# A change to a kernel

A Trainium2 kernel in raw Bass. Each change is traced through the code before it is run; then its result is given, and at the end why.

## The inputs

From the reference program:

~~~python
D_MODEL = 1024
BATCH = 1
SEQ = 256
DEPTH = 2
PLE_DIM = 256
EPS = 1e-6
CHUNK = 64
ROPE_THETA = 10000.0
RET_HEADS = 4
RET_DK = 128
RET_DV = 256
RET_QK = RET_HEADS * RET_DK
RET_V = RET_HEADS * RET_DV
GDN_HEADS = 8
GDN_DK = 128
GDN_DV = 128
GDN_QK = GDN_HEADS * GDN_DK
GDN_V = GDN_HEADS * GDN_DV
GDN_CONV_DIM = 2 * GDN_QK + GDN_V
CONV_WIDTH = 4
D_FF = 2816
N_EXPERTS = 8
TOP_K = 2
D_FF_EXPERT = 1408
N_DENSE = (DEPTH + 1) // 2
N_MOE = DEPTH // 2
OFF_RQ = RET_QK
OFF_RK = OFF_RQ + RET_QK
OFF_RV = OFF_RK + RET_V
OFF_RG = OFF_RV + RET_V
OFF_GQKV = OFF_RG + GDN_CONV_DIM
OFF_GZ = OFF_GQKV + GDN_V
OFF_GA = OFF_GZ + GDN_HEADS
OFF_GB = OFF_GA + GDN_HEADS
OFF_MG_RET = OFF_GB + D_MODEL
D_IN = OFF_MG_RET + D_MODEL
SPLIT_IDX = (OFF_RQ, OFF_RK, OFF_RV, OFF_RG, OFF_GQKV, OFF_GZ, OFF_GA, OFF_GB, OFF_MG_RET)
N_MIXERS = 2
N_A_LAYERS = (DEPTH + 1) // 2
N_B_LAYERS = DEPTH // 2
HG_EXPAND = 128
HG_HEADS = D_MODEL // HG_EXPAND
HG_KDIM = HG_EXPAND
HG_CHUNK = 32
def setup_inputs(seed=0):
    out = dict(first_inputs(seed))
    for name, value in second_inputs(seed + 1).items():
        if name != "x":
            out[name + "_2"] = value
    return out
def setup_inputs(seed=0):
    import zlib
    import numpy as np
    out = dict(_drawn_inputs(seed))
    spreads = {}
    factors = {'norm_ple': 8.0}
    for name, (base, spread) in spreads.items():
        noise = np.random.default_rng([zlib.crc32(name.encode()), seed]).standard_normal(out[name].shape)
        drawn = base * np.exp(spread * noise) if base else spread * noise
        out[name] = jnp.asarray(drawn.astype(out[name].dtype))
    for name, factor in factors.items():
        out[name] = (out[name] * factor).astype(out[name].dtype)
    return out
~~~

## The kernel

This version passes the check below. Parts that the changes do not touch are left out, as marked.

~~~python
from contextlib import ExitStack
import numpy as np
import concourse.bass as bass
from concourse import mybir
F32 = mybir.dt.float32
U32 = mybir.dt.uint32
I32 = mybir.dt.int32
ALU = mybir.AluOpType
ACT = mybir.ActivationFunctionType
AX = mybir.AxisListType.X
P = 128
T = 256
TT = T // P
D = 1024
KT = D // P
# ... lines 16 to 19 left out
HALF = 4
# ... lines 21 to 23 left out
GROUPS = (4, 4, 3)
# ... lines 25 to 29 left out
R = 6
SLOT = 2048
# ... lines 32 to 57 left out
    half = 64
# ... lines 59 to 100 left out
def build(nc, columns, ins, out, unit_freed):
    ctx = ExitStack()
    with ctx:
        def sb(name, shape, dt=F32):
            return ctx.enter_context(nc.sbuf_tensor(name, shape, dt))
        sems = []
        def sem(name):
            sems.append(ctx.enter_context(nc.semaphore(name)))
            return sems[-1]
        NCOL, NFIRST = ins["small"].shape[1], columns["first"][0]
        small = sb("small", [P, NCOL])
        ring = sb("ring", [P, R, SLOT])
        h = sb("h", [P, KT, T])
        xn = sb("xn", [P, TT, D])
        uT = sb("uT", [P, KT, T])
# ... lines 116 to 118 left out
        ps = [ctx.enter_context(nc.psum_tensor(f"ps{i}", [P, 1024], F32)) for i in range(4)]
# ... lines 120 to 122 left out
        def area(k0, n, **shape):
            v = work[:, int(k0 * 1024):int(k0 * 1024) + n]
            return v
# ... lines 126 to 146 left out
        small_in, rest_in, x_in, pos_in = sem("small_in"), sem("rest_in"), sem("x_in"), sem("pos_in")
        crow_in = sem("crow_in")
        slab_in = [sem(f"slab_in{i}") for i in range(R)]
        slab_used = sem("slab_used")
        psum_full = sem("psum_full")
        act_step, dve_step, pool_step = sem("act_step"), sem("dve_step"), sem("pool_step")
        h_new, u_raw, plg_raw, rb_out = sem("h_new"), sem("u_raw"), sem("plg_raw"), sem("rb_out")
        sq_done, sq_sum, ms_done, rstd_done = sem("sq_done"), sem("sq_sum"), sem("ms_done"), sem("rstd_done")
        diag_done, y_part = sem("diag_done"), sem("y_part")
        u_ready, u_mul, u_shift = sem("u_ready"), sem("u_mul"), sem("u_shift")
        nat_ready, t_by_dve, t_by_act = sem("nat_ready"), sem("t_by_dve"), sem("t_by_act")
        rope_in, rope_cos, rope_out = sem("rope_in"), sem("rope_cos"), sem("rope_out")
        rope_tab = sem("rope_tab")
        ret_v, ret_g, ret_s, ret_var, ret_rs = (sem(n) for n in ("ret_v", "ret_g", "ret_s", "ret_var", "ret_rs"))
        conv_in, conv_acc, conv_out, gz_out = sem("conv_in"), sem("conv_acc"), sem("conv_out"), sem("gz_out")
        ab_x, ab_abs, ab_soft, ab_bc, g_ready = sem("ab_x"), sem("ab_abs"), sem("ab_soft"), sem("ab_bc"), sem("g_ready")
        sq_out, nrm_root, qk_norm = sem("sq_out"), sem("nrm_root"), sem("qk_norm")
        v_beta, dec_arg, dec_exp, dec_mask, kb_out, a_out = (
            sem(n) for n in ("v_beta", "dec_arg", "dec_exp", "dec_mask", "kb_out", "a_out"))
        c_out, x_out, m_out, u_out, r_out = (sem(n) for n in ("c_out", "x_out", "m_out", "u_out", "r_out"))
        hn_sq, hn_ms, hn_rs = sem("hn_sq"), sem("hn_ms"), sem("hn_rs")
        sig_out, merged_out, gdn_lo = sem("sig_out"), sem("merged_out"), sem("gdn_lo")
        silu_out, hid_out, gate_b = sem("silu_out"), sem("hid_out"), sem("gate_b")
        rt_l, rt_nm, rt_e, rt_m, rt_idx, rt_sel = (sem(n) for n in ("rt_l", "rt_nm", "rt_e", "rt_m", "rt_idx", "rt_sel"))
        rows_out, pick_act, pick_dve, put_act, put_dve, rows_act, rows_dve, put_done = (
            sem(n) for n in ("rows_out", "pick_act", "pick_dve", "put_act", "put_dve", "rows_act", "rows_dve", "put_done"))
        cond_out, mod_out, y_out = sem("cond_out"), sem("mod_out"), sem("y_out")
        ada_in, ada_sum = [sem(f"ada_in{i}") for i in range(4)], sem("ada_sum")
        hg_q, hg_f, hg_lb, hg_ff, hg_ln, hg_b, hg_exp, hg_mul, hg_nat, hg_a, hg_s, hg_lo = (
            sem(n) for n in ("hg_q", "hg_f", "hg_lb", "hg_ff", "hg_ln", "hg_b", "hg_exp", "hg_mul", "hg_nat", "hg_a", "hg_s", "hg_lo"))
        at_v, at_s, at_p, at_t, at_o, at_lse, at_lo, at_part = (
            sem(n) for n in ("at_v", "at_s", "at_p", "at_t", "at_o", "at_lse", "at_lo", "at_part"))
        y_zero, gate_row, ple_out, plg_out, hg_v, hg_gt, tab_sin = (
            sem(n) for n in ("y_zero", "gate_row", "ple_out", "plg_out", "hg_v", "hg_gt", "tab_sin"))
# ... lines 181 to 186 stand in the diff
            sem(n) for n in ("q_phase", "q_snap", "q_sum", "q_out", "tq_ready"))
        out_done = sem("out_done")
        block = ctx.enter_context(nc.Block())
        T_ORDER = []
        S_ORDER = []
# ... lines 192 to 201 left out
        def turned(name):
            return T_ORDER.index(name) + 1
        slabs = []
        def slab_list():
            def wide(name, w, k0, n, c0, c):
                slabs.append((name, w[k0:k0 + n * P, c0:c0 + c].rearrange("(k p) c -> p k c", p=P), n, c))
# ... lines 208 to 218 left out
            def ffn(name, e_count):
                slabs.append((name, None, e_count, 0))
            for l in range(DEPTH):
# ... lines 222 to 229 left out
                for j in range(2):
                    linear(f"mgret{l}", w, OFF_MR + j * 512, 512)
                    linear(f"brret{l}", ins["w_br_ret"][l], j * 512, 512)
                linear(f"mggdn{l}", w, OFF_MG, D)
# ... lines 234 to 304 left out
        slot_of, pair_before, holds = {}, {}, {}
# ... lines 306 to 310 left out
        slab_n = [0]
# ... lines 312 to 316 left out
        def tick(s_, by=1):
            ticks[id(s_)] = ticks.get(id(s_), 0) + by
            last[0] = (s_, ticks[id(s_)])
            if s_ is psum_full:
                full_at[current[0]] = last[0]
            return s_
        def take_unit(pe, name, slot=None, held=True):
            if slot is None:
                slot = next_slot[0] % ring_pairs[0]
                next_slot[0] = slot + 1
            slot_of[name], pair_before[name] = slot, holds.get(slot)
            holds[slot] = current[0] = name
            if held and pair_before[name] in freed:
                k_, v_ = freed[pair_before[name]]
                pe.wait_ge(by_name[k_], v_)
            return ps[slot]
        def filled(name):
            full_at[name] = last[0]
        def full(eng, name):
            eng.wait_ge(*full_at[name])
            return ps[slot_of[name]]
        def free(name):
            freed_now[name] = (name_of[id(last[0][0])], last[0][1])
# ... lines 340 to 343 left out
        def dstep(dve, i_):
            steps["dve"] += 1
            i_.then_inc(tick(dve_step), 1)
            dve.wait_ge(dve_step, steps["dve"])
# ... lines 348 to 359 left out
        extra = [0]
        raw_used = {}
        def linear_t(pe, slab, unit, src=uT, first=None, early=False, between=None, ready=None):
# ... lines 363 to 376 left out
        def linear_t_tile(pe, acc, w, half, m, src, first=None):
            for k in range(4):
                if first is not None:
                    u_wait(pe, first, half * 4 + k)
                mm = pe.matmul(acc[:, m * T:(m + 1) * T], w[:, k, m * P:(m + 1) * P],
                               src[:, half * 4 + k, :], start=(half == 0 and k == 0 and m % 2 == 0),
                               stop=(half == 1 and k == 3), skip_group_check=True)
            return mm
        def linear_n(pe, slab, unit, src=uT, halves=2):
# ... lines 386 to 394 left out
        def slab_wait(eng, m):
            eng.wait_ge(slab_in[m % R], 16 * (m // R + 1))
        quad_no, quad_at = {}, {}
        Q_PHASES, Q_SNAPS = 6, 4
        tq = [xn.rearrange("p t d -> p (t d)")[:, 512 * i:512 * (i + 1)].rearrange("p (k t) -> p k t", t=P) for i in range(4)]
        def token_blocks(src):
            return [[src[:, 4 * a:4 * a + 4, t * P:(t + 1) * P] for t in range(TT)] for a in range(2)]
# ... lines 402 to 404 left out
        def quad_phases_pe(pe, slab, natural, src=uT, sums=tq, sums_ready=None, first=None, s1=None, before_last=None,
                           slots=None):
            Q = quad_no[slab] = len(quad_no)
# ... lines 408 to 418 left out
            T1, T2, T3, T4 = sums
# ... lines 420 to 483 left out
        def quad_snaps(act, slab, snaps, which=("P4", "P1", "P5", "P6")):
            Q = quad_no[slab]
# ... lines 486 to 488 left out
            where = {"P4": (0, u1[:, 512:1024]), "P1": (1, u0[:, 0:512]), "P5": (2, u1[:, 0:512]), "P6": (3, u0[:, 0:512])}
# ... lines 490 to 494 left out
        def quad_sums_dve(dve, slab, part):
            Q = quad_no[slab]
            at, _, _, s1, _ = quad_at[slab]
            A22, A11, A21, A12 = (ring[:, at[q] % R, :] for q in ("A22", "A11", "A21", "A12"))
# ... lines 499 to 517 left out
        def quad_add_dve(dve, slab, which, snaps, dst):
            Q = quad_no[slab]
# ... lines 520 to 522 left out
            if type(dst) is list:
                i, t = int(which[0]) - 1, int(which[1]) - 1
                out_, f = dst[i][:, :, t * P:(t + 1) * P], lambda x: x.rearrange("p (m t) -> p m t", t=P)
            elif dst.shape[1] == KT:
                i, t = int(which[0]) - 1, int(which[1]) - 1
                out_, f = dst[:, 4 * i:4 * i + 4, t * P:(t + 1) * P], lambda x: x.rearrange("p (m t) -> p m t", t=P)
            else:
                i, t = int(which[0]) - 1, int(which[1]) - 1
                out_, f = dst[:, t, i * 512:(i + 1) * 512], lambda x: x
# ... lines 532 to 552 left out
        def token_quad_dve(dve, name, src=uT, sums=tq):
            (B11, B12), (B21, B22) = token_blocks(src)
            T1, T2, T3, T4 = sums
# ... lines 556 to 605 left out
        def sum_pe(pe, name):
            n, sqb = SQ_ORDER.index(name), squares(name)
            acc = take_unit(pe, f"st{name}")
            if name in DIRECT or name == "final":
                for i, (a, b) in list(enumerate(PARTS))[name in DIRECT:]:
                    pe.wait_ge(sq_done, 4 * n + i + 1)
                    for k in range(a, b):
                        for t in range(TT):
                            if name == "final":
                                out_, by = acc[:, 2 * t:2 * t + 2], gsq[:, k, :]
                            else:
                                out_, by = acc[:, t:t + 1], ones[:, 0:1]
                            mm = pe.matmul(out_, sqb[:, k, t * P:(t + 1) * P], by, start=(k == PARTS[name in DIRECT][0] and t == 0),
                                           stop=(k == KT - 1), skip_group_check=True)
                if name in DIRECT:
                    pe.wait_ge(sq_sum, SUMMED.index(name) + 1)
                    for t in range(TT):
                        mm = pe.matmul(acc[:, t:t + 1], sq_acc[:, t * P:(t + 1) * P], ones[:, 0:1], start=False, stop=True,
                                       skip_group_check=True)
# ... lines 625 to 636 left out
            for t in range(TT):
                pe.matmul(acc[:, t:t + 1], sq_acc[:, t * P:(t + 1) * P], ones[:, 0:1], start=(t == 0), stop=False,
                          skip_group_check=True)
            pe.wait_ge(sq_done, 4 * n + 4)
            for t in range(TT):
                mm = pe.matmul(acc[:, t:t + 1], sqb[:, 7, t * P:(t + 1) * P], ones[:, 0:1], start=False, stop=True,
                               skip_group_check=True)
# ... lines 644 to 680 left out
        def halves_pe(pe, name, src, lo_ready, lo_n, slab, unit, dst, early=False):
# ... lines 682 to 715 left out
        def turn_dve(dve, name, dst, gain, shift=None, same=False):
# ... lines 717 to 726 left out
        def turn_act(act, name, dst, gain, shift=None, same=False):
# ... lines 728 to 755 left out
        def raw_dve(dve, name, k0, k1):
# ... lines 757 to 759 left out
            for k in range(k0, k1):
                dve.tensor_scalar(uT[:, k, :], h[:, k, :], gain[:, k:k + 1], None, ALU.mult).then_inc(tick(u_raw), 1)
# ... lines 762 to 764 left out
        def keep_dve(dve, name):
            dve.tensor_copy(rbs, full(dve, f"rb{name}")[:, 0:T]).then_inc(tick(rb_out), 1)
            free(f"rb{name}")
            dve.wait_ge(rb_out, RAW_ORDER.index(name) + 1)
            dve.wait_ge(u_raw, KT * (RAW_ORDER.index(name) + 1))
        def rescale_dve(dve, k0, k1):
            for k in range(k0, k1):
                dve.tensor_tensor(uT[:, k, :], uT[:, k, :], rbs, ALU.mult).then_inc(tick(u_ready), 1)
# ... lines 773 to 790 left out
        def rope_pool(pool, n, dst, cos, ready=None):
# ... lines 792 to 794 left out
        def rope_dve(dve, n, dst, sin, half, scale=None, ready=None):
# ... lines 796 to 806 left out
            if scale is not None:
                dstep(dve, i_)
                d4 = dst.rearrange("p (a t) -> p a t", a=4)
# ... lines 810 to 818 left out
        oT = xn.rearrange("p t d -> p (t d)").rearrange("p (k t) -> p k t", t=T)
# ... lines 820 to 838 left out
        sg = [area(k, 1024) for k in (25, 25, 8, 10)]
# ... lines 840 to 882 left out
        def decay_pe(pe, l, slot):
            acc = take_unit(pe, f"ab{l}", slot)
            wab = col(f"wab{l}").rearrange("p (k c) -> p k c", c=16)
            for t in range(TT):
                for k in range(KT):
                    mm = pe.matmul(acc[:, t * 16:(t + 1) * 16], uT[:, k, t * P:(t + 1) * P], wab[:, k, :],
                                   start=(k == 0), stop=(k == KT - 1))
            mm.then_inc(tick(psum_full), 1)
        def mixer_tail_pe(pe, l):
            linear_t(pe, f"gqkv{l}", f"gqkv{l}1")
            s = [(slot_of[f"gqkv{l}1"] + 1 + i) % 4 for i in range(4)]
            for what, phase in quad_phases_pe(pe, f"gk{l}", False, slots=(s[0], s[1])):
                phase()
                if what == "P1":
                    norm_sum_pe(pe, l, 0, s[2])
                if what == "P6":
                    norm_sum_pe(pe, l, 1, s[3])
            for what, phase in quad_phases_pe(pe, f"gv{l}", False, slots=(s[2], s[3])):
                phase()
                if what == "P5":
                    norm_sum_pe(pe, l, 2, s[0])
            for what, phase in quad_phases_pe(pe, f"gz{l}", True, slots=(s[0], s[1])):
                phase()
                if what == "P4":
                    decay_pe(pe, l, s[3])
                if what == "P5":
# ... lines 909 to 924 left out
            next_slot[0], ring_pairs[0] = 0, 3
            for half in range(2):
                solve_pe(pe, l, half)
            next_slot[0], ring_pairs[0] = 0, 4
            halves_pe(pe, f"ogdn{l}", o_gdn, gdn_lo, l + 1, f"brgdn{l}", f"brgdn{l}", oT)
# ... lines 930 to 950 stand in the diff
        def solve_pe(pe, l, half):
            def spread(n):
                i = l * GH + n
                pe.wait_ge(ab_bc, i + 1)
                acc = take_unit(pe, f"sp{l}{n}")
# ... lines 956 to 964 left out
                k, q = cv[:, 8 + n, :], cv[:, n, :]
                pe.matmul(acc[:, 0:T], k[:, 0:P], kb[n % 2], start=True, stop=True)
                pe.matmul(acc[:, T:384], k[:, P:T], kb[n % 2][:, P:T], start=True, stop=True)
                pe.matmul(acc[:, 512:768], k[:, 0:P], q, start=True, stop=True)
                pe.matmul(acc[:, 768:896], k[:, P:T], q[:, P:T], start=True, stop=True).then_inc(tick(psum_full), 1)
# ... lines 970 to 984 stand in the diff
            for i in range(8):
                mm = pe.transpose(acc[:, i * P:(i + 1) * P], XT[:, i, :], ident)
            mm.then_inc(tick(psum_full), 1)
            for lev in range(1, 7):
                pe.wait_ge(c_out, 7 * s + lev + 1)
                pe.wait_ge(x_out, 13 * s + 2 * lev)
                acc = take_unit(pe, f"m{lev}{l}{half}")
# ... lines 992 to 998 stand in the diff
                    for i in range(8):
                        mm = pe.matmul(acc[:, i * P:(i + 1) * P], XT[:, i, :], MS[:, i, :], start=True, stop=True)
                    mm.then_inc(tick(psum_full), 1)
                acc = take_unit(pe, f"q{lev}{l}{half}")
# ... lines 1003 to 1009 stand in the diff
                mm = pe.matmul(acc[:, i * P:(i + 1) * P], XT[:, i, :], vb[:, 0, (h0 + i) * P:(h0 + i + 1) * P],
                               start=True, stop=True)
            mm.then_inc(tick(psum_full), 1)
            pe.wait_ge(u_out, 2 * s + 1)
            acc = take_unit(pe, f"r{l}{half}")
            for i in range(HALF):
# ... lines 1016 to 1019 left out
            for i in range(HALF):
                mm = pe.matmul(acc[:, i * P:(i + 1) * P], XT[:, HALF + i, :], vb[:, 1, (h0 + i) * P:(h0 + i + 1) * P],
# ... lines 1022 to 1025 left out
            for i in range(HALF):
# ... lines 1027 to 1032 left out
        def mixer_act(act, l):
# ... lines 1034 to 1042 left out
            for j in range(2):
# ... lines 1044 to 1047 left out
                act.activation(cin[j % 2][:, :, 3:259], acc[:, :].rearrange("p (a t) -> p a t", a=4), ACT.Copy).then_inc(tick(conv_in), 1)
# ... lines 1049 to 1054 left out
            quad_snaps(act, gk, conv_snaps, ("P4", "P1"))
# ... lines 1056 to 1058 left out
            quad_snaps(act, gk, conv_snaps, ("P5", "P6"))
# ... lines 1060 to 1062 left out
            quad_snaps(act, gv, conv_snaps, ("P4", "P1"))
            conv_silu(act, l, 2)
            square_act(act, l, 2)
            quad_snaps(act, gv, conv_snaps, ("P5", "P6"))
# ... lines 1067 to 1071 left out
            quad_snaps(act, gz, conv_snaps, ("P4",))
            act.activation(nea, col(f"alog{l}"), ACT.Exp).then_inc(tick(ab_abs), 1)
            quad_snaps(act, gz, conv_snaps, ("P1",))
# ... lines 1075 to 1080 left out
            act.activation(gbeta[:, :, 2:4], acc[:, 0:32].rearrange("p (t c) -> p c t", t=TT)[:, 8:16, :], ACT.Sigmoid).then_inc(tick(ab_soft), 1)
            quad_snaps(act, gz, conv_snaps, ("P5", "P6"))
# ... lines 1083 to 1085 left out
            act.activation(o_gdn, o_gdn, ACT.Silu).then_inc(tick(gz_out), 1)
            turn_act(act, f"oret{l}", oT, col(f"ret_gn{l}"))
            for half in range(2):
                s = 2 * l + half
                for n in range(half * HALF, half * HALF + HALF):
# ... lines 1091 to 1105 stand in the diff
                    i_ = act.activation(u, full(act, unit)[:, 0:512], ACT.Copy)
                    i_.then_inc(tick(u_out), 1)
                    free(unit)
                act.activation(hsqr, full(act, f"o{l}{half}")[:, :], ACT.Square).then_inc(tick(hn_sq), 1)
# ... lines 1110 to 1120 stand in the diff
                i_ = act.activation(cacc[j % 2][:, a, :], src[:, a, :], ACT.Copy,
                                    scale=w[:, (4 * j + a) * 4 + 3:(4 * j + a) * 4 + 4])
            return i_
        def conv_tap_act(act, l, j, slab):
            n = 6 * l + j
            act.wait_ge(conv_acc, n - 1)
            act.wait_ge(conv_out, n - 1)
            act.wait_ge(q_out, 4 * quad_no[slab] + 2 * (j % 2) + 2)
# ... lines 1129 to 1146 left out
        def mixer_dve(dve, l):
# ... lines 1148 to 1152 left out
            for half in range(2):
                dve.wait_ge(slab_used, raw_used[f"mix{l}"] - 1 + half)
# ... lines 1155 to 1162 left out
            for which in ("11", "12", "21"):
                quad_add_dve(dve, f"rv{l}", which, snap_buffers(8), v_ret)
            quad_add_dve(dve, f"rv{l}", "22", snap_buffers(8), v_ret)
            dve.wait_ge(q_out, 4 * (quad_no[f"rv{l}"] + 1))
# ... lines 1167 to 1285 left out
            if l == 0:
                dve.wait_ge(merged_out, 4)
# ... lines 1288 to 1290 left out
        def merge_dve(dve, l, br, j):
            unit = f"br{br}{l}{j}"
            i = 4 * l + 2 * (br == "gdn") + j
            acc = full(dve, unit)
            dve.wait_ge(sig_out, i + 1)
            if i:
                dve.wait_ge(merged_out, i)
            m = merged[:, 4 * j:4 * j + 4, :].rearrange("p k t -> p (k t)")
            gate = sg[2 * (br == "gdn") + j]
            if br == "ret":
                dve.tensor_tensor(m, acc[:, :], gate, ALU.mult).then_inc(tick(merged_out), 1)
                free(unit)
            else:
                dstep(dve, dve.tensor_tensor(btmp, acc[:, :], gate, ALU.mult))
                free(unit)
                dve.tensor_tensor(m, m, btmp, ALU.add).then_inc(tick(merged_out), 1)
        def add_h(dve, units, following):
            for i, (a, b) in enumerate(PARTS):
                unit = units[a // 4]
                if i == 1:
                    dve.wait_ge(*bank_at[unit])
                    acc = ps[slot_of[unit]]
# ... lines 1313 to 1327 left out
        def solve_dve(dve, l, half):
            s = 2 * l + half
            h0 = half * HALF
            def decay(n):
                unit = f"sp{l}{n}"
                acc = full(dve, unit)
                d = dec[n % 2]
                dve.tensor_scalar(d[:, 0:T], acc[:, 0:T], gcn[:, n:n + 1], 0.0, ALU.subtract, ALU.min)
# ... lines 1336 to 1352 stand in the diff
            dve.tensor_tensor(XT, idb, CT, ALU.subtract).then_inc(tick(x_out), 1)
            unit = f"x0{l}{half}"
# ... lines 1355 to 1360 stand in the diff
                    unit = f"p{lev}{l}{half}"
                    acc = full(dve, unit)
# ... lines 1363 to 1375 stand in the diff
            i_ = dve.tensor_tensor(v, v, acc[:, 0:512], ALU.subtract)
            i_.then_inc(tick(r_out), 1)
            free(unit)
            o = o_gdn[:, :, half * 512:(half + 1) * 512].rearrange("p t (n c) -> p t n c", c=P)
            if half == 0:
# ... lines 1381 to 1383 left out
        def head_norm_dve(dve, n, unit, gated, hsqr):
# ... lines 1385 to 1393 left out
            src = hsqr.rearrange("p (t n c) -> p t n c", n=4, c=P) if len(gated.shape) == 4 else hsqr.rearrange("p (n c) -> p n c", c=P)
            dstep(dve, dve.tensor_tensor(gated, gated, src, ALU.mult))
# ... lines 1396 to 1401 left out
        def mixer_pool(pool, l):
# ... lines 1403 to 1416 left out
            for half in range(2):
                s = 2 * l + half
                h0 = half * HALF
                for n in range(h0, h0 + HALF):
# ... lines 1421 to 1428 left out
                pool.wait_ge(a_out, 2 * (l * GH + h0 + HALF))
                for lev in range(7):
                    if lev == 1:
                        pool.wait_ge(x_out, 13 * s + 1)
                    if lev >= 2:
                        pool.wait_ge(m_out, 6 * s + lev - 1)
                    m = col(f"mg{lev}").unsqueeze(1).broadcast_to([P, HALF, P])
                    pool.tensor_tensor(CT[:, 0:HALF, :], AT[:, :, 0:P], m, ALU.mult)
                    pool.tensor_tensor(CT[:, HALF:8, :], AT[:, :, T:384], m, ALU.mult).then_inc(tick(c_out), 1)
# ... lines 1438 to 1471 left out
        def quad_up_pe(pe, name, e, g):
# ... lines 1473 to 1478 left out
            T1, T2, T3, T4 = token_sums(name)
            S1, S2, S3, S4 = (s_[:, 0:4 * w].rearrange("p (k c) -> p k c", c=w) for s_ in w_sums)
            first = e + g == 0
            def product(acc, weights, x, start, u0=None, freed_slabs=0):
                for m in range(n):
                    for k in range(4):
# ... lines 1485 to 1488 left out
                        if freed_slabs and m == 0 and k == 0:
                            mm.then_inc(tick(slab_used, freed_slabs), freed_slabs)
                mm.then_inc(tick(up_phase), 1)
            for what in quad_order(name, e, g):
                if what == "P1":
                    if not first:
                        pe.wait_ge(quad_out, QUADS * G - 1)
                    slab_wait(pe, at["g0"])
                    product(a, slab_view(at["g0"], w), lo[0], True, 0 if first else None)
                elif what == "P2":
                    slab_wait(pe, at["g1"])
                    product(b, slab_view(at["g1"], w), hi[0], True, 4 if first else None)
                elif what == "P4":
                    if first:
                        pe.wait_ge(t_sum, 1 + [f for f, _ in FFNS].index(name))
                    slab_wait(pe, at["u1"])
# ... lines 1505 to 1519 left out
        def quad_up_act(act, name, e, g):
# ... lines 1521 to 1527 left out
            for dst, acc, what in ((p1, a, "P1"), (p4, d, "P4"), (u2, a, "P6"), (p5, c, "P5")):
                act.wait_ge(up_phase, C_PHASES * G + order.index(what) + 1)
                act.activation(dst[:, 0:n], acc[:, 0:n], ACT.Copy).then_inc(tick(snap_out), 1)
            act.wait_ge(quad_out, QUADS * G + 3)
            act.activation(sil[:, 0:2 * n], sil[:, 0:2 * n], ACT.Silu).then_inc(tick(silu_out), 1)
        def sums_dve(dve, name, e, g, part):
# ... lines 1534 to 1536 left out
            A11, A21, A22, A12 = (ring[:, at[q] % R, 0:n] for q in ("g0", "u0", "u1", "g1"))
            if part == 0:
                if e + g:
                    dve.wait_ge(up_phase, C_PHASES * (G - 1) + 5)
                slab_wait(dve, at["u0"])
                slab_wait(dve, at["u1"])
                dstep(dve, dve.tensor_tensor(S1, A21, A22, ALU.add))
                slab_wait(dve, at["g0"])
                dve.tensor_tensor(S2, S1, A11, ALU.subtract).then_inc(tick(w_sum), 1)
# ... lines 1546 to 1552 left out
        def token_sums_dve(dve, name, which):
            lo = [uT[:, 0:4, t * P:(t + 1) * P] for t in range(TT)]
            hi = [uT[:, 4:8, t * P:(t + 1) * P] for t in range(TT)]
            T1, T2, T3, T4 = token_sums(name)
# ... lines 1557 to 1596 left out
        def quad_loop_dve(dve, name, e_count):
            groups = [(e, g) for e in range(e_count) for g in range(3)]
            for i, (e, g) in enumerate(groups):
                following = groups[i + 1] if i + 1 < len(groups) else None
                early = following is not None and e + g == 0
# ... lines 1602 to 1638 left out
        def down_banks(name):
            gate, up, y0, y1 = ffn_at[name][1]
            return {"P1": gate[:, 0:512], "P2": gate[:, 512:D], "P3": up[:, 0:512], "P4": y0[:, 0:512], "P5": y0[:, 512:D],
                    "P6": y1[:, 0:512], "P7": y1[:, 512:D]}
        def dense_down_pe(pe, name):
# ... lines 1644 to 1647 left out
            def product(what, i):
                A11, A12, A21, A22 = down_weights(name, i)
                (B11, B12), (B21, B22) = down_tokens(i)
                T1, T2, T3, T4 = down_t(i)
                S1, S2, S3, S4 = down_s(i)
                w, x_ = {"P1": (A11, B11), "P2": (A12, B21), "P3": (S4, B22), "P4": (A22, T4), "P5": (S1, T1),
# ... lines 1654 to 1779 left out
        def down_tokens_dve(dve, name, i):
            (B11, B12), (B21, B22) = down_tokens(i)
            T1, T2, T3, T4 = down_t(i)
# ... lines 1783 to 1793 left out
        def down_sums_dve(dve, name, i):
            A11, A12, A21, A22 = down_weights(name, i)
# ... lines 1796 to 1806 left out
        def down_out_dve(dve, name):
# ... lines 1808 to 1810 left out
            dst = h if into else y_of
# ... lines 1812 to 1817 left out
            dve.tensor_tensor(y11, y11 if into else y_snap, banks["P2"], ALU.add).then_inc(tick(out_sem), 1)
            free(f"{name}gate")
            dve.wait_ge(down_phase, down_at(name, "both", "P6"))
            dstep(dve, dve.tensor_tensor(y_w, y_snap, banks["P6"], ALU.add))
            dve.wait_ge(down_phase, down_at(name, "both", "P5"))
            dstep(dve, dve.tensor_tensor(y_u4, y_w, banks["P5"], ALU.add))
# ... lines 1824 to 1827 left out
            dve.tensor_tensor(y_v, y_w, banks["P4"], ALU.subtract).then_inc(tick(y_mix), 1)
# ... lines 1829 to 1833 left out
            dve.tensor_tensor(y12, y12 if into else y_u4, banks["P3"], ALU.add).then_inc(tick(out_sem), 1)
# ... lines 1835 to 1838 left out
            dve.tensor_tensor(y21, y21 if into else y_v, banks["P7"], ALU.add).then_inc(tick(out_sem), 1)
            dve.tensor_tensor(y22, y22 if into else y_u4, banks["P7"], ALU.add).then_inc(tick(out_sem), 1)
# ... lines 1841 to 2169 left out
        def ple_act(act, l):
# ... lines 2171 to 2174 left out
            def gate(i):
                a, b = PARTS[i]
                unit = f"plg{l}{a // 4}"
                if i == 0:
                    act.wait_ge(plg_raw, l + 1)
                    part = flat8(plg)[:, a * T:b * T]
                    act.activation(part, part, ACT.Sigmoid).then_inc(tick(plg_out), 1)
                    return
                if i == 1:
                    act.wait_ge(*bank_at[unit])
                    acc = ps[slot_of[unit]]
                else:
                    acc = full(act, unit)
                act.activation(flat8(plg)[:, a * T:b * T], acc[:, (a % 4) * T:(a % 4 + b - a) * T], ACT.Sigmoid).then_inc(tick(plg_out), 1)
                if i == 3:
                    free(unit)
# ... lines 2191 to 2349 left out
        S = [area(k, 1024).rearrange("p (n c) -> p n c", c=P) for k in (20, 2, 3, 4, 5, 14, 15, 21)]
# ... lines 2351 to 2572 left out
        def attention_order():
# ... lines 2574 to 2578 left out
            beside = {0: {"P1": "s1", "P2": "t0", "P6": "s2 t1", "P3": "o0", "P7": "s3"},
# ... lines 2580 to 2675 left out
        def attn_dve(dve):
# ... lines 2677 to 2726 left out
            for what, g, j, p in AT_SEQ:
                if what == "ph":
                    slab, dst = f"at{g}{j}", av[g] if j == 2 else rope_pair
# ... lines 2730 to 2767 left out
                elif what == "o":
# ... lines 2769 to 2774 left out
                    src = acc[:, :].rearrange("p (t n c) -> p t n c", t=TT, c=P)[:, :, 0:2, :]
                    dst = ao[g][:, :, j * 256:(j + 1) * 256].rearrange("p t (n c) -> p t n c", c=P)
# ... lines 2777 to 2870 left out
        def ffn_load(sp, e, slot, piece, gate, up, down):
            what, a, b = piece
            if what == "d":
                dst = ring[:, slot, 0:b * D].rearrange("p (k c) -> p k c", c=D)
                src = down(e, a * P, b * P).rearrange("a (k p) c -> p (a k) c", p=P)
            else:
                w = GROUPS[a] * P
                dst = ring[:, slot, 0:4 * w].rearrange("p (k c) -> p k c", c=w)
                src = (gate if what == "g" else up)(e, b * 512, sum(GROUPS[:a]) * P, w)
                src = src.rearrange("a (k p) c -> p (a k) c", p=P)
# ... lines 2881 to 2893 left out
        def _(sp):
            sp.dma_start(flat8(h), ins["x"]).then_inc(x_in, 16)
            n = 0
            for name, src, kt, c in slabs[:slab_n[0]]:
                if src is not None:
# ... lines 2899 to 2902 left out
                    dst = ring[:, n % R, 0:kt * c].rearrange("p (k c) -> p k c", c=c)
# ... lines 2904 to 2906 left out
                gate, up, down = ffn_weights(name)
# ... lines 2908 to 2961 left out
~~~

## The check

Each version is built for the chip and then run in the instruction-level simulator with its race detector on. The run must end, and the outputs must be finite and agree with the reference within bounds. A version can fail by a data race, a semaphore race, a deadlock, NaN or inf, wrong values, a read of memory that it has not written, or a refusal by the build. The simulator fills memory that was never written with NaN and refuses most reads of bytes that still belong to an earlier tile.

## Change 1, to the kernel above

~~~diff
--- before.py
+++ after.py
@@ -181,6 +181,7 @@
         up_phase, snap_out, quad_out, w_sum, t_sum = (
             sem(n) for n in ("up_phase", "snap_out", "quad_out", "w_sum", "t_sum"))
         gsq_done = sem("gsq_done")
+        gate_tq_ready = sem("gate_tq_ready")
         down_phase, d_tok, d_sum, y_copy, y_mix, y_new = (
             sem(n) for n in ("down_phase", "d_tok", "d_sum", "y_copy", "y_mix", "y_new"))
         q_phase, q_snap, q_sum, q_out, tq_ready = (
@@ -930,21 +931,131 @@
             for j in range(2):
                 linear_t(pe, f"wo{l}", f"wo{l}{j}", merged, early=bool(j),
                          ready=lambda half: pe.wait_ge(merged_out, 4 * l + 3 + half))
-        BESIDE = (("mgret", 0), ("brret", 0), ("mgret", 1), ("brret", 1), ("mggdn", 0), ("mggdn", 1))
         beside_slab = [None]
-        def beside_pe(pe, l, i):
-            name, j = BESIDE[i // 8]
+        gate_tq = [area(4 + 0.5 * i, 512).rearrange("p (k t) -> p k t", t=P) for i in range(4)]
+        gate_snap = {"P1": area(13.5, 256), "P4": area(13.75, 256), "P5": area(17.5, 256), "P6": area(17.75, 256)}
+        GATE_PHASES = ("P1", "P4", "P2", "P5", "P6", "P3", "P7")
+        gate_slab = {}
+        def gate_weights(unit):
+            s = [ring[:, (gate_slab[unit] + h) % R, :].rearrange("p (k c) -> p k c", c=512) for h in range(2)]
+            return {f"A{i + 1}{h + 1}": s[h][:, :, i * 256:(i + 1) * 256] for i in range(2) for h in range(2)}
+        def gate_sums(unit):
+            acc = ps[slot_of[unit]]
+            return {q: acc[:, 256 * i:256 * (i + 1)] for i, q in enumerate("abcd")}
+        def gate_phase_pe(pe, l, name, j, what):
+            unit = f"{name}{l}{j}"
+            if what == "P1":
+                quad_no[unit] = len(quad_no)
+                assert all(slabs[slab_n[0] + h][0] == f"{name}{l}" for h in range(2))
+                gate_slab[unit] = slab_n[0] + extra[0]
+                slab_n[0] += 2
+                take_unit(pe, unit, 3)
+            Q, A, acc = quad_no[unit], gate_weights(unit), gate_sums(unit)
+            (B11, B12), (B21, B22) = token_blocks(uT)
+            T1, T2, T3, T4 = gate_tq
+            if what == "P1":
+                slab_wait(pe, gate_slab[unit])
+                w, x_, to, start = A["A11"], B11, acc["a"], True
+            elif what == "P4":
+                slab_wait(pe, gate_slab[unit] + 1)
+                pe.wait_ge(gate_tq_ready, l + 1)
+                w, x_, to, start = A["A22"], T4, acc["d"], True
+            elif what == "P2":
+                w, x_, to, start = A["A12"], B21, acc["b"], False
+            elif what == "P5":
+                pe.wait_ge(q_sum, 4 * Q + 1)
+                w, x_, to, start = A["A22"], T1, acc["c"], False
+            elif what == "P6":
+                pe.wait_ge(q_sum, 4 * Q + 3)
+                pe.wait_ge(q_snap, 4 * Q + 1)
+                w, x_, to, start = A["A11"], T2, acc["a"], False
+            elif what == "P3":
+                pe.wait_ge(q_sum, 4 * Q + 4)
+                pe.wait_ge(q_snap, 4 * Q + 3)
+                w, x_, to, start = A["A12"], B22, acc["c"], False
+            else:
+                pe.wait_ge(q_snap, 4 * Q + 4)
+                w, x_, to, start = A["A21"], T3, acc["a"], False
+            for m in range(2):
+                for k in range(4):
+                    mm = pe.matmul(to[:, m * P:(m + 1) * P], w[:, k, m * P:(m + 1) * P], x_[:, k, :],
+                                   start=(start and m == 0 and k == 0), stop=True, skip_group_check=True)
+            if what == "P7":
+                mm.then_inc(tick(slab_used, 2), 2)
+            else:
+                mm.then_inc(tick(q_phase), 1)
+        def gate_wait(eng, unit, what):
+            if what == "P7":
+                eng.wait_ge(slab_used, gate_slab[unit] + 2)
+            else:
+                eng.wait_ge(q_phase, Q_PHASES * quad_no[unit] + GATE_PHASES.index(what) + 1)
+        def gate_snap_act(act, unit, *which):
+            acc = gate_sums(unit)
+            where = {"P1": "a", "P4": "d", "P5": "c", "P6": "a"}
+            for what in which:
+                if what == "P1":
+                    act.wait_ge(q_out, 4 * quad_no[unit])
+                gate_wait(act, unit, what)
+                act.activation(gate_snap[what], acc[where[what]], ACT.Copy).then_inc(tick(q_snap), 1)
+        def gate_sums_dve(dve, unit, *parts):
+            Q, A = quad_no[unit], gate_weights(unit)
+            for part in parts:
+                if part == 0:
+                    gate_wait(dve, unit, "P4")
+                    out_, a, b, op = "A22", "A21", "A22", ALU.add
+                elif part == 1:
+                    dve.wait_ge(q_sum, 4 * Q + 1)
+                    out_, a, b, op = "A21", "A11", "A21", ALU.subtract
+                elif part == 2:
+                    gate_wait(dve, unit, "P1")
+                    dve.wait_ge(q_sum, 4 * Q + 2)
+                    out_, a, b, op = "A11", "A22", "A11", ALU.subtract
+                else:
+                    gate_wait(dve, unit, "P2")
+                    dve.wait_ge(q_sum, 4 * Q + 3)
+                    out_, a, b, op = "A12", "A12", "A11", ALU.subtract
+                dve.tensor_tensor(A[out_], A[a], A[b], op).then_inc(tick(q_sum), 1)
+        def gate_add_dve(dve, unit, dst, *which):
+            Q, acc = quad_no[unit], gate_sums(unit)
+            f = lambda x: x.rearrange("p (m t) -> p m t", t=P)
+            d4 = dst.rearrange("p (m t) -> p m t", t=T)
+            for what in which:
+                i, t = int(what[0]) - 1, int(what[1]) - 1
+                out_ = d4[:, 2 * i:2 * i + 2, t * P:(t + 1) * P]
+                if what == "11":
+                    gate_wait(dve, unit, "P2")
+                    dve.wait_ge(q_snap, 4 * Q + 1)
+                    i_ = dve.tensor_tensor(out_, f(gate_snap["P1"]), f(acc["b"]), ALU.add)
+                elif what == "12":
+                    gate_wait(dve, unit, "P3")
+                    dve.wait_ge(q_snap, 4 * Q + 4)
+                    i_ = dve.tensor_tensor(out_, f(gate_snap["P6"]), f(acc["c"]), ALU.add)
+                elif what == "21":
+                    gate_wait(dve, unit, "P7")
+                    i_ = dve.tensor_tensor(out_, f(acc["a"]), f(gate_snap["P4"]), ALU.subtract)
+                else:
+                    i_ = dve.tensor_tensor(out_, f(gate_snap["P5"]), f(acc["a"]), ALU.add)
+                i_.then_inc(tick(q_out), 1)
+            if "22" in which:
+                free(unit)
+        def beside_steps(l, half):
+            gate = lambda name, j: [lambda pe, what=what: gate_phase_pe(pe, l, name, j, what) for what in GATE_PHASES]
+            branch = lambda j: [lambda pe, i=i: branch_pe(pe, l, j, i) for i in range(8)]
+            if half == 0:
+                return iter(gate("mgret", 0) + branch(0) + gate("mgret", 1))
+            return iter(branch(1) + gate("mggdn", 0) + gate("mggdn", 1))
+        def branch_pe(pe, l, j, i):
+            name = "brret"
             part, m = i // 4 % 2, i % 4
             unit = f"{name}{l}{j}"
-            src = oT if name == "brret" else uT
-            if name == "brret" and i % 16 == 8 and j == 0:
+            if i == 0 and j == 0:
                 pe.wait_ge(t_by_dve, turned(f"oret{l}"))
                 pe.wait_ge(t_by_act, turned(f"oret{l}"))
-            if i % 8 == 0:
+            if i == 0:
                 take_unit(pe, unit, 3)
             if m == 0:
                 beside_slab[0] = take_slab(pe, f"{name}{l}")
-            mm = linear_t_tile(pe, ps[slot_of[unit]], beside_slab[0], part, m, src)
+            mm = linear_t_tile(pe, ps[slot_of[unit]], beside_slab[0], part, m, oT)
             if m == 3:
                 mm.then_inc(tick(slab_used), 1)
                 filled(unit)
@@ -970,15 +1081,16 @@
             if half == 0:
                 pe.wait_ge(qk_norm, 4 * l + 4)
             h0 = half * HALF
+            beside = beside_steps(l, half)
             spread(h0)
             for n in range(h0, h0 + HALF):
                 if n + 1 < h0 + HALF:
                     spread(n + 1)
                 gram(n)
-                for i in range(2):
-                    beside_pe(pe, l, 24 * half + 2 * (n - h0) + i)
-            for i in range(8, 12):
-                beside_pe(pe, l, 24 * half + i)
+                for i in range(2 if n + 1 < h0 + HALF else 1):
+                    next(beside)(pe)
+            for i in range(3):
+                next(beside)(pe)
             s = 2 * l + half
             pe.wait_ge(x_out, 13 * s + 1)
             acc = take_unit(pe, f"x0{l}{half}")
@@ -992,7 +1104,7 @@
                 for i in range(8):
                     mm = pe.matmul(acc[:, i * P:(i + 1) * P], CT[:, i, :], X[:, i, :], start=True, stop=True)
                 mm.then_inc(tick(psum_full), 1)
-                beside_pe(pe, l, 24 * half + 10 + 2 * lev)
+                next(beside)(pe)
                 pe.wait_ge(m_out, 6 * s + lev)
                 if lev < 6:
                     acc = take_unit(pe, f"p{lev}{l}{half}")
@@ -1003,7 +1115,7 @@
                 for i in range(8):
                     mm = pe.matmul(acc[:, i * P:(i + 1) * P], MS[:, i, :], XT[:, i, :], start=True, stop=True)
                 mm.then_inc(tick(psum_full), 1)
-                beside_pe(pe, l, 24 * half + 11 + 2 * lev)
+                next(beside)(pe)
             pe.wait_ge(x_out, 13 * s + 13)
             acc = take_unit(pe, f"u1{l}{half}")
             for i in range(HALF):
@@ -1091,15 +1203,32 @@
                     i = l * GH + n
                     act.wait_ge(dec_arg, i + 1)
                     act.activation(dec[n % 2], dec[n % 2], ACT.Exp).then_inc(tick(dec_exp), 1)
+                    if half == 0 and n:
+                        gate_snap_act(act, f"mgret{l}0", *(("P1", "P4"), ("P5",), ("P6",))[n - 1])
                 if half == 0:
                     merge_gate_act(act, l, "ret", 0)
+                else:
+                    gate_snap_act(act, f"mggdn{l}0", "P1", "P4")
+                late = f"mgret{l}1" if half == 0 else f"mggdn{l}1"
                 for lev in range(1, 7):
+                    if half == 1 and lev == 2:
+                        gate_snap_act(act, f"mggdn{l}0", "P5")
+                    if lev == 4:
+                        gate_snap_act(act, late, "P1")
+                    if lev == 6:
+                        gate_snap_act(act, late, "P6")
                     unit = f"m{lev}{l}{half}"
                     i_ = act.activation(MS.rearrange("p n c -> p (n c)"), full(act, unit)[:, :], ACT.Copy)
                     i_.then_inc(tick(m_out), 1)
                     free(unit)
                     if half == 1 and lev == 2:
-                        merge_gate_act(act, l, "gdn", 0)
+                        gate_snap_act(act, f"mggdn{l}0", "P6")
+                    if lev == 4:
+                        gate_snap_act(act, late, "P4")
+                        if half == 1:
+                            merge_gate_act(act, l, "gdn", 0)
+                    if lev == 5:
+                        gate_snap_act(act, late, "P5")
                 merge_gate_act(act, l, ("ret", "gdn")[half], 1)
                 for j, u in enumerate((U1, U2)):
                     unit = f"u{j + 1}{l}{half}"
@@ -1110,11 +1239,9 @@
             turn_lo_act(act, f"ogdn{l}", oT, col(f"gdn_gn{l}").broadcast_to([P, KT]))
         def merge_gate_act(act, l, br, j):
             unit = f"mg{br}{l}{j}"
-            acc = full(act, unit)
-            if br == "ret" and j == 1:
-                act.wait_ge(merged_out, 4 * l + 1)
-            act.activation(sg[2 * (br == "gdn") + j], acc[:, :], ACT.Sigmoid).then_inc(tick(sig_out), 1)
-            free(unit)
+            act.wait_ge(q_out, 4 * quad_no[unit] + 4)
+            gate = sg[2 * (br == "gdn") + j]
+            act.activation(gate, gate, ACT.Sigmoid).then_inc(tick(sig_out), 1)
         def last_tap_act(act, l, j, src):
             w = col(f"conv{l}")
             for a in range(4):
@@ -1336,17 +1463,33 @@
                 dve.tensor_scalar(d[:, T:384], acc[:, P:T], gcn[:, GH + n:GH + n + 1], 0.0, ALU.subtract, ALU.min).then_inc(tick(dec_arg), 1)
                 dve.tensor_tensor(kb[n % 2], cv[:, 8 + n, :], acc[:, 512:768], ALU.mult).then_inc(tick(kb_out), 1)
                 free(unit)
+            early = f"mgret{l}0" if half == 0 else f"mggdn{l}0"
+            late = f"mgret{l}1" if half == 0 else f"mggdn{l}1"
+            early_sg, late_sg = (sg[2 * half + j] for j in range(2))
             decay(h0)
             for n in range(h0, h0 + HALF):
                 if n + 1 < h0 + HALF:
                     decay(n + 1)
+                if half == 0 and n == 0:
+                    (B11, B12), (B21, B22) = token_blocks(uT)
+                    T1, T2, T3, T4 = gate_tq
+                    dstep(dve, dve.tensor_tensor(T1, B12, B11, ALU.subtract))
+                    dstep(dve, dve.tensor_tensor(T2, B22, T1, ALU.subtract))
+                    dve.tensor_tensor(T4, T2, B21, ALU.subtract)
+                    dve.tensor_tensor(T3, B22, B12, ALU.subtract).then_inc(tick(gate_tq_ready), 1)
                 unit = f"gr{l}{n}"
                 acc = full(dve, unit)
                 dve.wait_ge(dec_mask, 2 * (l * GH + n) + 2)
                 dve.tensor_tensor(AT[:, n - h0, :], acc[:, 0:384], decS[n % 2], ALU.mult).then_inc(tick(a_out), 1)
                 dve.tensor_tensor(QK[:, n - h0, :], acc[:, 512:896], decI[n % 2], ALU.mult).then_inc(tick(a_out), 1)
                 free(unit)
-            if half == 1:
+                if half == 0 and n < 3:
+                    gate_sums_dve(dve, early, *((0, 1), (2,), (3,))[n])
+                if half == 0 and n == 2:
+                    gate_add_dve(dve, early, early_sg, "11")
+            if half == 0:
+                gate_add_dve(dve, early, early_sg, "12", "21", "22")
+            else:
                 merge_dve(dve, l, "ret", 1)
             dve.wait_ge(c_out, 7 * s + 1)
             idb = ident.unsqueeze(1).broadcast_to([P, 8, P])
@@ -1355,6 +1498,8 @@
             i_ = dve.tensor_copy(X.rearrange("p n c -> p (n c)"), full(dve, unit)[:, :])
             i_.then_inc(tick(x_out), 1)
             free(unit)
+            if half == 1:
+                gate_sums_dve(dve, early, 0, 1, 2)
             xf, xtf = X.rearrange("p n c -> p (n c)"), XT.rearrange("p n c -> p (n c)")
             for lev in range(1, 7):
                 if lev < 6:
@@ -1363,13 +1508,30 @@
                     i_ = dve.tensor_tensor(xf, xf, acc[:, :], ALU.subtract)
                     i_.then_inc(tick(x_out), 1)
                     free(unit)
+                if lev == 3:
+                    if half == 0:
+                        merge_dve(dve, l, "ret", 0)
+                    else:
+                        gate_add_dve(dve, early, early_sg, "21", "22")
                 unit = f"q{lev}{l}{half}"
                 acc = full(dve, unit)
                 i_ = dve.tensor_tensor(xtf, xtf, acc[:, :], ALU.subtract)
                 i_.then_inc(tick(x_out), 1)
                 free(unit)
-                if half == 0 and lev == 2:
-                    merge_dve(dve, l, "ret", 0)
+                if half == 1 and lev == 1:
+                    gate_sums_dve(dve, early, 3)
+                    gate_add_dve(dve, early, early_sg, "11")
+                if half == 1 and lev == 2:
+                    gate_add_dve(dve, early, early_sg, "12")
+                if lev == 4:
+                    gate_sums_dve(dve, late, 0, 1, 2)
+                if lev == 5:
+                    gate_sums_dve(dve, late, 3)
+                    if half == 0:
+                        dve.wait_ge(merged_out, 4 * l + 1)
+                    gate_add_dve(dve, late, late_sg, "11")
+                if lev == 6:
+                    gate_add_dve(dve, late, late_sg, "12", "21", "22")
             unit = f"r{l}{half}"
             acc = full(dve, unit)
             v = vb[:, 1, half * 512:(half + 1) * 512]
~~~

### Trace

1. Hunks in order.
 - Semaphores: `gate_tq_ready` added.
 - PE helpers: `beside_pe` becomes seven-product gate phases plus `branch_pe`. New SBUF views are `gate_tq` (areas 4 to 6) and `gate_snap` (13.5 to 14, 17.5 to 18). PSUM is pair 3, cut into a, b, c, d of 256 columns. Semaphores are `q_phase`, `q_sum`, `q_snap`, `q_out`, `slab_used`.
 - `solve_pe`: steps come from an iterator.
 - `mixer_act`: snaps are added around the MS copies.
 - `merge_gate_act`: Sigmoid in place in `sg`, after `q_out`.
 - `solve_dve`: token sums, weight sums and gate adds; `merge_dve(ret, 0)` moves to level 3.

2. Does the iterator run dry? Half 0 holds 7+8+7 = 22 steps and half 1 holds 8+7+7 = 22. The gram loop takes 2+2+2+1 = 7, `for i in range(3)` takes 3, and six levels take 12. The total is 22, so both lists are used exactly.

3. Slab order. The printed list gives mgret 0, brret 0, mgret 1, brret 1, mggdn, and the PE consumes them in that order. Each 512-column slab is 4 × 512 = 2048 = SLOT, which agrees with `linear_t_tile`'s four k per half. P7 increments `slab_used` by 2, after P3 has waited for the fourth in-place sum, so no slab is released while DVE still edits it.

4. Algebra.
 - A22 becomes A21+A22 (S1) after P4. A21 becomes A11−A21 (S3). A11 becomes S1−A11 (S2) after P1. A12 becomes A12−S2 (S4) after P2.
 - T1 = B12−B11, T2 = B22−T1, T4 = T2−B21, T3 = B22−B12.
 - Bank a accumulates P1, +P6, +P7, and c accumulates P5+P3.
 - Outputs are P1+P2, U2+P5+P3, U3−P4 and U3+P5. These are the four correct blocks.

5. Could the flags spoil a sum? P1 and P4 set `start` only at m=0, k=0, clearing the bits of bank 0 and bank 1 respectively. The b and c columns are then clear, so their first matmul overwrites and later ones add. P4 comes before P5 and P1 before P2, so neither clear destroys a live partial sum.

6. Counts per gate. There are six `q_phase` (P7 uses `slab_used`), four `q_snap` in order P1, P4, P5, P6, four `q_sum` and four `q_out`. P6 waits snap 1 before adding into a, P3 waits snap 3 before adding into c, and P7 waits snap 4. Each overwrite of a column follows its own snapshot.

7. Deadlock, half 0 early gate.
 - PE runs spread 0, spread 1, gram 0, P1, P4. P4 waits `gate_tq_ready`, which DVE raises after decay 1 and before it needs gram 0.
 - P5 follows gram 1 and needs `q_sum` 1, made after gr 0.
 - P6 follows gram 2 and needs the third sum, made after gr 1. P3 needs the fourth, made after gr 2.
 - ACT takes P1 and P4 after exp 1, P5 after exp 2 and P6 after exp 3.
 - No cycle appears.

8. Deadlock, half 0 late gate. P1 follows q3 and needs pair 3 from `merge_dve(ret, 0)`, placed on DVE before q3's subtraction; the branch's last tile was issued after m3. P4 follows m4, P2 follows q4, P5 follows m5 (sums 0 to 2 come after level 4), P6 follows q5, P3 follows m6, P7 follows q6. The level 6 P6 snapshot on ACT precedes m6's copy, and P6 needs neither. This closes.

9. Half 1. Branch 1 fills eight steps; mggdn 0 runs P1, P4 before x0, P2 and P5 in level 1, P6 and P3 in level 2, P7 in level 3. DVE's "21" and "22" sit between p3 and q3, and P7 was issued before p3. P1 of mggdn 1 follows q3. No cycle.

10. `sg[0]` and `sg[1]` are the same area 25. The late adds in half 0 run after `dve.wait_ge(merged_out, 4 * l + 1)`, so the old gate has been consumed. That removed ACT wait is replaced on DVE.

11. Who else uses areas 4 to 6, 13.5 to 14 and 17.5 to 18 at this time? The map is left out; no fault is taken from it. T4 has no increment of its own, but T3's follows it on the strict FIFO of VectorE.

12. Are simultaneous PSUM accesses kept off one bank? Pair 3 is [P, 1024] fp32, two 2 KiB banks: a and b share bank 0, c and d share bank 1. The Trainium skill's PSUM page says that TensorE writing and ScalarE or VectorE reading one bank and quadrant together is an error even at disjoint columns, and that ordering must go by bank.

13. P2 against the P1 snapshot, half 0 early. ACT runs `act.activation(gate_snap["P1"], acc["a"])` once P1 is done. P2 writes b in the same bank, and its branch has no wait at all: `w, x_, to, start = A["A12"], B21, acc["b"], False`. Between them on PE lie P4, spread 2 and gram 1. Pair 0 for spread 2 and pair 1 for gram 1 are freed by DVE's decays 0 and 1, both before any snapshot. Some waits in `spread` and `gram` are left out. No printed one names the P1 snapshot. In half 1, P2 follows m1 and precedes the wait on `m_out`, which ACT raises only after the snapshots, so that chain does not order it either.

14. P6 against the "11" add. DVE reads `f(acc["b"])` in bank 0 after P2 and snap 1. P6 writes a in bank 0, waiting only `q_sum` 4Q+3 and `q_snap` 4Q+1. "11" is issued after the fourth sum, so it comes after P6's last condition and nothing holds P6 for it. Late gate: PE goes from q5 straight to P6 while DVE does q5's subtraction, sum 3, then "11". Neither waits for the other, and P6 is a run of eight matmuls.

15. P5 against the P4 snapshot. d and c share bank 1, and P5 waits only for `q_sum` 1. In the late gate the P4 snapshot follows m4's copy on ACT, so the wait on `m_out` for level 4 does not cover it. In half 1's early gate that snapshot precedes m1's copy and P5 follows the wait, so it is ordered there.

16. The older quad products give every snapshot region 512 columns, a whole bank (`u0[:, 0:512]`, `u1[:, 512:1024]`), so halving the regions is what brings writer and reader into one bank.

17. Weighing. Algebra, counts, slabs and waits for data hold up. The unordered same-bank pairs of steps 13 to 15 are the fault met first, beginning with P1's snapshot and P2 in layer 0, half 0. If the check looks only at byte overlap, the version could pass. The forecast is a PSUM bank conflict between the PE's product and a reader on ScalarE or VectorE.

Verdict before the run: it fails with a data race (chance of passing: 36 in 100).

### Result

The version failed with a data race.

~~~text
PsumBankConflict: PSUM bank conflict (core 0): PE WRITE(ps3) and the earlier Activation READ(ps3) both use PSUM bank 6, partitions 0-31, and nothing orders them: the earlier instruction is Activation instruction #86 and engine PE is only synchronized with Activation instructions through #84.
Prior Instruction I-11524 : ACT Activation wait:S[q_phase]>=31 out=[dt.float32@work_set+13824:[[26624, 128], [1, 256]]] in=[dt.float32@ps3_set:[[1024, 128], [1, 256]], 0, 1, 0] func=ActivationFunctionType.Copy  update:S[q_snap]++1
Current Instruction I-743 :  PE Matmult out=[dt.float32@ps3_set+256:[[1024, 128], [1, 128]]] in=[dt.float32@uT_set+1024:[[2048, 128], [1, 128]], dt.float32@ring_set+10240:[[12288, 128], [1, 128]]] start_tensor_calc=False stop_tensor_calc=True tile_size=(128, 128) tile_position=(0, 0) 
~~~

## Trying a fix

Step 13 found it: `q_phase>=31` is the Activation's P1 snapshot for Q = 5, and the PE write at `ps3_set+256` is P2 into b, both in bank 6. Steps 14 and 15 name the same slip at P6 and P5. Each product needs a wait for its bank's reader.

~~~diff
--- before.py
+++ after.py
@@ -962,11 +962,14 @@
                 w, x_, to, start = A["A22"], T4, acc["d"], True
             elif what == "P2":
+                pe.wait_ge(q_snap, 4 * Q + 1)
                 w, x_, to, start = A["A12"], B21, acc["b"], False
             elif what == "P5":
                 pe.wait_ge(q_sum, 4 * Q + 1)
+                pe.wait_ge(q_snap, 4 * Q + 2)
                 w, x_, to, start = A["A22"], T1, acc["c"], False
             elif what == "P6":
                 pe.wait_ge(q_sum, 4 * Q + 3)
                 pe.wait_ge(q_snap, 4 * Q + 1)
+                pe.wait_ge(q_out, 4 * Q + 1)
                 w, x_, to, start = A["A11"], T2, acc["a"], False
             elif what == "P3":
~~~

P2 now follows the P1 snapshot, P5 the P4 snapshot, and P6 the "11" add, which also keeps that add apart from the P6 snapshot. The new risk is deadlock. In all four gates the awaited snapshot or add needs only PE work issued earlier, so no cycle is seen. The remaining risk is the left-out map: `gate_tq`, `gate_snap` and the earlier writes into `sg` could still race with another user of those areas. Chance of passing: 70 in 100.

The patched version passed the check.

The run confirms that the patched version passes and that no deadlock or area clash stops it; it was not run on a chip. The patch cures the fault. Since "11" follows the fourth sum on DVE, P6 now waits for that sum too. P6's old `q_snap` wait is redundant after P2's. The P5 and P6 waits were not tested alone.

## Why change 1 failed

The rule, stated in the Trainium skill's PSUM page and enforced by the check, is that two engines on one bank × quadrant at once collide even at disjoint columns; the page gives error 1004 and mostly wrong data for the reader. On a chip this happens only if the accesses overlap in time. Before the change, `merge_gate_act` read the unit once, between `full` and `free`.

The trace in hindsight. The forecast was right. Step 13 decided it, building on step 12's bank layout, and named the reported pair.

Steps 14 and 15 named P6 against "11" and P5 against the P4 snapshot. No message shows either; the patched version orders both.

Step 17's doubt whether only byte overlap is checked is settled: bank sharing counts. Step 13 worked beside left-out waits in `spread` and `gram`; the message confirms that none of them orders this pair. Step 11 left the area map open; the failing run did not settle it, and the patched version's pass shows no clash there. Step 4's "Bank a" is misnamed: `a` is a region of 256 columns, half of a bank, as step 12 lays out.

To carry over. When a change packs several accumulators into one PSUM bank, order any two accesses to that bank and quadrant by different engines, TensorE writes and ScalarE or VectorE reads and writes alike, one before the other, whichever columns they name.
